# Four-layer conditioned transformer trunk with feed-forward halves and three mixer kinds

A Trainium2 kernel in Tile, and a series of changes to it. Each change is traced through the code, then its result is given.

`run` walks a plan of twelve stages: each layer has an `ffn`, a mixer (`diff`, `rwkv` or `slide`) and a second `ffn`, and the activations stay on chip as eight `x` tiles. `load` brings a weight unit in by DMA and splits it into a high and a low part, and `mm3` adds three matmuls of such parts into PSUM. PSUM has four tags, "psa" to "psd", of two banks each, while `ada_unit` prepares the shift, scale and gate tiles for the stages ahead. In the mixers each head or unit is a generator, and `step` advances all active ones by one `yield`, so that the code interleaves their work. Tile derives every semaphore from the tile accesses, and the slots of each tag bound how far the engines run ahead.

## The inputs

The reference program's inputs, by name, type and shape:

~~~text
x: float32 [1, 256, 1024]
c: float32 [1, 1024]
norm_g: float32 [4, 3, 1024]
ada_w: float32 [4, 1024, 9216]
ada_b: float32 [4, 9216]
ffn_w_in: float32 [4, 2, 1024, 5632]
ffn_w_out: float32 [4, 2, 2816, 1024]
da_w_qkv: float32 [2, 1024, 3072]
da_w_o: float32 [2, 1024, 1024]
da_q_norm_g: float32 [2, 64]
da_k_norm_g: float32 [2, 64]
da_lambda: float32 [2, 4, 64]
da_subln_g: float32 [2, 128]
rw_mu: float32 [1, 6, 1024]
rw_w_rkv: float32 [1, 3, 1024, 1024]
rw_w_o: float32 [1, 1024, 1024]
rw_decay_w0: float32 [1, 1024]
rw_decay_w1: float32 [1, 1024, 64]
rw_decay_w2: float32 [1, 64, 1024]
rw_iclr_a0: float32 [1, 1024]
rw_iclr_a1: float32 [1, 1024, 64]
rw_iclr_a2: float32 [1, 64, 1024]
rw_gate_g1: float32 [1, 1024, 160]
rw_gate_g2: float32 [1, 160, 1024]
rw_k_k: float32 [1, 1024]
rw_k_a: float32 [1, 1024]
rw_r_k: float32 [1, 16, 64]
rw_lnx_g: float32 [1, 1024]
rw_lnx_b: float32 [1, 1024]
sw_w_qkv: float32 [1, 1024, 1280]
sw_w_o: float32 [1, 1024, 1024]
sw_q_norm_g: float32 [1, 64]
sw_k_norm_g: float32 [1, 64]
sw_sinks: float32 [1, 16]
~~~

## The kernel

This version passes the check below. Parts that the changes do not touch are left out, as marked.

~~~python
import math
from contextlib import ExitStack
import numpy as np
import concourse.bass as bass
from concourse import mybir
F32 = mybir.dt.float32
F32R = mybir.dt.float32r
I32 = mybir.dt.int32
AF = mybir.ActivationFunctionType
ALU = mybir.AluOpType
AX = mybir.AxisListType
P = 128
D = 1024
T = 256
ND = 8
DEPTH = 4
DFF = 2816
NPAIR = DFF // 256
NEG = -1e30
EXPM05 = math.exp(-0.5)
def lambda_init(layer):
    return 0.8 - 0.6 * math.exp(-0.3 * layer)
VEC = {}
def _vec_layout():
    off = 0
    def put(name, n):
        nonlocal off
        VEC[name] = (off, n)
        off += n
# ... lines 30 to 41 left out
NVEC = _vec_layout()
CON = {}
def _const_layout():
    off = 0
    for name, n in (("ident", 128), ("ones", 128), ("bo", 128), ("abo", 128), ("mask", 640), ("zmask", 256),
                    ("lev", 6 * 128), ("reset", 256)):
        CON[name] = (off, n)
        off += n
    return off
NCON = _const_layout()
def _constants():
    c = np.zeros((P, NCON), np.float32)
    def put(name, a):
        o, n = CON[name]
        c[:, o:o + n] = a
# ... lines 57 to 74 left out
def _cols(v):
    v = np.asarray(v)
    n = v.size // D
    return v.reshape(n, ND, P).transpose(2, 0, 1).reshape(P, n * ND)
def _swap(w):
    s = w.shape
    return w.reshape(s[:-1] + (s[-1] // P, 2, 64))[..., ::-1, :].reshape(s)
def _colunits(w):
    n = w.shape[1] // 256
    return np.ascontiguousarray(w.reshape(ND, P, n, 256).transpose(2, 1, 0, 3).reshape(n, P, 2048))
def _rowunits(w):
    n = w.shape[0] // 256
    return np.ascontiguousarray(w.reshape(n, 2, P, D).transpose(0, 2, 1, 3).reshape(n, P, 2048))
# ... lines 88 to 93 left out
    def put(name, a):
        off, n = VEC[name]
        v[:, off:off + n] = a
# ... lines 97 to 148 left out
_INS = ["xT", "cb", "vec", "con", "lam", "ada", "ffi", "ffo", "daqk", "dav", "dao", "swqk", "swv", "swo", "rwr", "rwo",
        "rwl1", "rwl1b", "rwl2"]
FULL = [(l, s) for l in range(DEPTH) for s in range(3)]
class Trunk:
    def __init__(self, tc, ctx, aps, plan):
        self.tc, self.nc, self.A, self.plan = tc, tc.nc, aps, plan
        e = ctx.enter_context
        self.cst = e(tc.tile_pool(name="cst", bufs=1))
        self.xp = e(tc.tile_pool(name="xp", bufs=9))
        self.sm = e(tc.tile_pool(name="sm", bufs=2))
        self.nrm = e(tc.tile_pool(name="nrm", bufs=2))
        self.hp = e(tc.tile_pool(name="hp", bufs=10))
        self.sl = e(tc.tile_pool(name="sl", bufs=4))
        self.pp = e(tc.tile_pool(name="pp", bufs=2, space=bass.MemoryType.PSUM))
        self.adp = None
        self.uid = 0
    def n(self, s):
        self.uid += 1
        return f"{s}_{self.uid}"
    def ps(self, tag):
        return self.pp.tile([P, 512], F32, tag="ps" + tag, name=self.n("ps" + tag))
    def slab(self, tag, shape=(P, 2048), dtype=F32):
        return self.sl.tile(list(shape), dtype, tag=tag, name=self.n(tag))
    def load(self, src, cols=2048):
        nc = self.nc
        raw = self.slab("raw")
        hi = self.slab("hi", dtype=F32R)
        lo = self.slab("lo", dtype=F32R)
        nc.sync.dma_start(raw[:, :cols], src)
        for o in range(0, cols, 1024):
            sl = slice(o, min(o + 1024, cols))
            nc.scalar.copy(hi[:, sl], raw[:, sl])
            nc.vector.tensor_tensor(lo[:, sl], raw[:, sl], hi[:, sl].bitcast(F32), op=ALU.subtract)
        return hi, lo
    def mm3(self, out, whi, wlo, ahi, alo, start, stop):
        nc = self.nc
        nc.tensor.matmul(out, whi, ahi, start=start, stop=False, skip_group_check=True)
        nc.tensor.matmul(out, whi, alo, start=False, stop=False, skip_group_check=True)
        nc.tensor.matmul(out, wlo, ahi, start=False, stop=stop, skip_group_check=True)
    def setup(self):
        nc, A = self.nc, self.A
        cb = self.cst.tile([P, D], F32, name="cb")
        nc.scalar.dma_start(cb, A["cb"])
        self.cond = cb
        nc.scalar.activation(cb, cb, AF.Silu)
        self.vec = self.cst.tile([P, NVEC], F32, name="vec")
        nc.scalar.dma_start(self.vec, A["vec"])
        self.con = self.cst.tile([P, NCON], F32, name="con")
        o = CON["abo"][0]
        nc.scalar.dma_start(self.con[:, :o], A["con"][:, :o])
        self.x = []
        for d in range(ND):
            t = self.xp.tile([P, T], F32, tag="x", name=self.n("x"))
            nc.scalar.dma_start(t, A["xT"][:, d * T:(d + 1) * T])
            self.x.append(t)
        self.con_rest = o
        self.mods, self.mods_p = {}, {}
        self.ada_q = []
        for l, s in self.plan:
            self.ada_q += [(l, 3 * s + m, u) for u in range(4) for m in range(2)]
            self.ada_q += [(l, 3 * s + 2, u) for u in range(4)]
        self.ada_raw = {}
    def c(self, name):
        o, n = CON[name]
        return self.con[:, o:o + n]
    def v(self, name, i=0):
        o, n = VEC[name]
        return self.vec[:, o + i:o + i + 1]
    def ada_unit(self):
# ... lines 218 to 221 left out
        if self.adp is not None:
            w = self.adp.tile([P, 2048], F32, tag="ada", name=self.n("ada"))
# ... lines 224 to 226 left out
        if u == 0:
            self.ada_raw[(l, m)] = self.sm.tile([P, ND], F32, tag="modr", bufs=5, name=self.n("modr"))
# ... lines 229 to 234 left out
        if u == 0:
            self.mods_p[(l, m)] = self.sm.tile([P, ND], F32, tag="mod", bufs=12, name=self.n("mod"))
        first = l * 3 + m // 3 == self.plan[0][0] * 3 + self.plan[0][1] and m % 3 < 2
        lo, hi = (2 * u, 2 * u + 2) if first else (0, ND)
        if first or u == 3:
            o = VEC["ada_b"][0] + l * 72 + m * 8
            b = self.vec[:, o + lo:o + hi]
            t, raw = self.mods_p[(l, m)][:, lo:hi], raw[:, lo:hi]
            kind, s = m % 3, m // 3
            if kind == 0:
                nc.vector.tensor_tensor(t, raw, b, op=ALU.add)
            elif kind == 1:
                nc.vector.tensor_tensor(raw, raw, b, op=ALU.add)
                o = VEC["norm_g"][0] + (l * 3 + s) * 8
                nc.vector.scalar_tensor_tensor(t, raw, 1.0, self.vec[:, o + lo:o + hi], op0=ALU.add, op1=ALU.mult)
            else:
                nc.vector.tensor_tensor(t, raw, b, op=ALU.add)
                if s != 1:
                    nc.vector.tensor_scalar_mul(t, t, 0.5)
        if u == 3:
            self.mods[(l, m)] = self.mods_p[(l, m)]
    def ada(self, n):
        for _ in range(n):
            self.ada_unit()
    def pump(self, l, n):
        self.acc_p += self.rate[(l, 1)] / n
        k = int(self.acc_p + 1e-6)
        self.acc_p -= k
        self.ada(k)
    def mod(self, l, m):
        while (l, m) not in self.mods:
            self.ada_unit()
        return self.mods[(l, m)]
    def rsqrt(self, ps, n, scale, eps, pool, floor=None):
        nc = self.nc
        w = n * 32
        t = pool.tile([P, w], F32, tag=f"rsq{n}", name=self.n("rsqt"))
        nc.vector.transpose(t, ps)
        m = self.sm.tile([P, n], F32, tag=f"rm{n}", bufs=3, name=self.n("rm"))
        first = t.rearrange("p (j q) -> p j q", q=32)[:, :, 0]
        if floor is None:
            nc.vector.tensor_scalar(m, first, scale, eps, op0=ALU.mult, op1=ALU.add)
        else:
            nc.vector.tensor_scalar(m, first, scale, floor, op0=ALU.mult, op1=ALU.max)
        y = self.sm.tile([P, n], F32, tag=f"ry{n}", bufs=3, name=self.n("ry"))
        u = self.sm.tile([P, n], F32, tag=f"ru{n}", bufs=3, name=self.n("ru"))
        nc.vector.tensor_scalar(y.bitcast(I32), m.bitcast(I32), 1, None, op0=ALU.logical_shift_right)
        nc.vector.tensor_scalar(y.bitcast(I32), y.bitcast(I32), -1, 0x5f3759df, op0=ALU.mult, op1=ALU.add)
        for _ in range(3):
            nc.vector.tensor_tensor(u, y, y, op=ALU.mult)
            nc.vector.scalar_tensor_tensor(u, u, -0.5, m, op0=ALU.mult, op1=ALU.mult)
            nc.vector.scalar_tensor_tensor(y, u, 1.5, y, op0=ALU.add, op1=ALU.mult)
        r = pool.tile([P, w], F32, tag=f"rsq{n}", name=self.n("rsq"))
        nc.vector.transpose(r, y.unsqueeze(2).to_broadcast([P, n, 32]))
        return r
    def stat_begin(self):
        self.ssum = None
    def stat_add(self, d):
        nc = self.nc
        sq = self.nrm.tile([P, T], F32, tag="sq", bufs=2, name=self.n("sq"))
        nc.scalar.activation(sq, self.x[d], AF.Square)
        if d == 0:
            self.ssum = sq
        elif d < ND - 1:
            s = self.nrm.tile([P, T], F32, tag="ssum", name=self.n("ssum"))
            nc.gpsimd.tensor_tensor(s, self.ssum, sq, op=ALU.add)
            self.ssum = s
        else:
            ps = self.ps("c")
            nc.tensor.matmul(ps[:, :T], self.c("ones"), self.ssum, start=True, stop=False)
            nc.tensor.matmul(ps[:, :T], self.c("ones"), sq, start=False, stop=True)
            self.stat = ps
    def rstd(self):
        return self.rsqrt(self.stat[:, :T], 8, 1.0 / D, 1e-6, self.nrm)
    def pre(self, d, nxt):
# ... lines 310 to 312 left out
        if d == 0:
            ss = self.sm.tile([P, 2, ND, 2], F32R, tag="shs", bufs=1, name=self.n("shs"))
            nc.gpsimd.memset(ss.bitcast(F32), 0.0)
            nc.scalar.copy(ss[:, 0, :, 0], sh)
            nc.vector.tensor_tensor(ss[:, 1, :, 0], sh, ss[:, 0, :, 0].bitcast(F32), op=ALU.subtract)
            self.shs = ss
            self.xh = []
        h = self.hp.tile([P, 2, T + 2], F32R, tag="h", name=self.n("xh"))
        nc.scalar.activation(h[:, 0, :T], self.x[d], AF.Copy, scale=a[:, d:d + 1])
        nc.vector.scalar_tensor_tensor(h[:, 1, :T], self.x[d], a[:, d:d + 1], h[:, 0, :T].bitcast(F32), op0=ALU.mult,
                                       op1=ALU.subtract)
        nc.gpsimd.tensor_copy(h[:, :, T:], self.shs[:, :, d])
        self.xh.append(h)
    def make_h(self, l, s, tp, keep=False):
        nc = self.nc
        sh = self.mod(l, 3 * s)
        a = self.mod(l, 3 * s + 1)
        r = self.rs = self.rstd()
        hs = []
        for d in range(ND):
            ac, sc = a[:, d:d + 1], sh[:, d:d + 1]
            if keep:
                t = tp.tile([P, T], F32, tag="hfk", bufs=ND, name=self.n("hfk"))
                nc.vector.scalar_tensor_tensor(t, self.x[d], ac, r, op0=ALU.mult, op1=ALU.mult)
                nc.scalar.activation(t, t, AF.Identity, bias=sc)
                hs.append(t)
                continue
            t = tp.tile([P, T], F32, tag="t1", bufs=self.t1, name=self.n("xr"))
            nc.vector.scalar_tensor_tensor(t, self.x[d], ac, r, op0=ALU.mult, op1=ALU.mult)
            h = self.hp.tile([P, 2, T + 2], F32R, tag="h", name=self.n("h"))
            nc.scalar.activation(h[:, 0, :T], t, AF.Identity, bias=sc)
            nc.vector.scalar_tensor_tensor(h[:, 1, :T], t, sc, h[:, 0, :T].bitcast(F32), op0=ALU.add,
                                           op1=ALU.subtract)
            hs.append(h[:, :, :T])
        return hs
    def first_four(self, w, hs, tag):
        banks = [self.ps("a"), self.ps("a"), self.ps(tag), self.ps(tag)]
        src, n = (self.xh, T + 2) if self.xh else (hs, T)
        for k, fs in [(k, (0, 1, 2)) for k in range(ND)] + [(k, (3,)) for k in range(ND)]:
            for f in fs:
                self.project(w[f // 2], 2, src, [banks[f // 2 * 2][:, :n], banks[f // 2 * 2 + 1][:, :n]], ks=(k,),
                             fs=(f % 2,), own=True)
        raw = bool(self.xh)
        self.xh = None
        return banks, raw
    def unraw(self, bank, out, tag="ub"):
        nc = self.nc
        b = self.sm.tile([P, 1], F32, tag=tag, bufs=4, name=self.n(tag))
        nc.scalar.copy(b, bank[:, T:T + 1])
        nc.vector.tensor_tensor(out, bank[:, :T], self.rs, op=ALU.mult)
        return b
    def split(self, pool, tag, bufs, src, sbuf=True):
        nc = self.nc
        w = T + 2 if tag == "h" else T
        t = pool.tile([P, 2, w], F32R, tag=tag, bufs=bufs, name=self.n(tag))[:, :, :T]
        nc.scalar.copy(t[:, 0], src)
        nc.vector.tensor_tensor(t[:, 1], src, t[:, 0].bitcast(F32), op=ALU.subtract)
        return t
    def accs(self):
        c = [self.ps("c"), self.ps("c")]
        return c + [self.ps("b"), self.ps("b")]
    def out_part(self, acc, w, acts, first, last, ds):
        hi = w[0].rearrange("p (k c) -> p k c", k=2)
        lo = w[1].rearrange("p (k c) -> p k c", k=2)
        for d in ds:
            o = acc[d // 2][:, (d % 2) * T:(d % 2 + 1) * T]
            for f in range(2):
                cs = slice(d * P, (d + 1) * P)
                self.mm3(o, hi[:, f, cs], lo[:, f, cs], acts[f][0], acts[f][1],
                         start=(first and f == 0 and d % 2 == 0), stop=(last and f == 1))
    def out_last(self, acc, w, acts, gate, first=False):
        for d in range(0, ND, 2):
            self.out_part(acc, w, acts, first, True, (d, d + 1))
            self.residual(acc, d, gate)
            self.residual(acc, d + 1, gate)
    def residual(self, acc, d, gate):
        nc = self.nc
        t = self.xp.tile([P, T], F32, tag="x", name=self.n("x"))
        nc.vector.scalar_tensor_tensor(t, acc[d // 2][:, (d % 2) * T:(d % 2 + 1) * T], gate[:, d:d + 1], self.x[d],
                                       op0=ALU.mult, op1=ALU.add)
        self.x[d] = t
        if self.nxt is not None:
            self.stat_add(d)
            if not (self.nxt[1] == 1 and self.nxt[0] % 3 == 1):
                self.pre(d, self.nxt)
    def project(self, w, u, hs, out, korder=False, ks=range(ND), fs=None, own=False):
        hi = w[0].rearrange("p (k c) -> p k c", k=ND)
        lo = w[1].rearrange("p (k c) -> p k c", k=ND)
        fs = range(u) if fs is None else fs
        korder = korder or len(ks) == 1
        for k, f in ([(k, f) for k in ks for f in fs] if korder else [(k, f) for f in fs for k in ks]):
            cs = slice(f * P, (f + 1) * P)
            self.mm3(out[f], hi[:, k, cs], lo[:, k, cs], hs[k][:, 0], hs[k][:, 1], start=(k == 0 and (own or f == 0)), stop=(k == ND - 1))
    def load_rest(self):
        o = self.con_rest
        if o:
            self.nc.scalar.dma_start(self.con[:, o:], self.A["con"][:, o:])
            self.con_rest = 0
    def ffn(self, l, s):
        nc, A = self.nc, self.A
        half = 0 if s == 0 else 1
        base = (l * 2 + half) * NPAIR
        self.t1 = 4
        with ExitStack() as c:
            hp = c.enter_context(self.tc.tile_pool(name=self.n("fh"), bufs=1))
            self.adp = c.enter_context(self.tc.tile_pool(name=self.n("ad"), bufs=2))
            hs = None
            gs, wos = {}, {}
            acc = None
            pump = 0.0
            for j in range(NPAIR + 1):
                if j == 2:
                    self.load_rest()
                if j < NPAIR:
                    wg = self.load(A["ffi"][(base + j) * 2])
                    wu = self.load(A["ffi"][(base + j) * 2 + 1])
                    if j:
                        wos[j - 1] = self.load(A["ffo"][base + j - 1])
                    pump += self.rate[(l, s)] / NPAIR
                    k = int(pump)
                    pump -= k
                    self.ada(k)
                    g = hp.tile([P, 2, 2, T], F32R, tag="g", bufs=2, name=self.n("g"))
                    sil = hp.tile([P, 512], F32, tag="sil", bufs=2, name=self.n("sil"))
                    gf = hp.tile([P, 512], F32, tag="gf", bufs=2, name=self.n("gf"))
                    if j == 0:
                        hs = self.make_h(l, s, hp)
                        banks, raw = self.first_four((wg, wu), hs, "d")
                        for f in range(2):
                            fs = slice(f * T, (f + 1) * T)
                            bg, bu = banks[f], banks[2 + f]
                            if raw:
                                cg = self.unraw(bg, sil[:, fs])
                                cu = self.unraw(bu, gf[:, fs])
                                nc.scalar.activation(sil[:, fs], sil[:, fs], AF.Silu, bias=cg)
                                nc.vector.scalar_tensor_tensor(gf[:, fs], gf[:, fs], cu, sil[:, fs], op0=ALU.add,
                                                               op1=ALU.mult)
                            else:
                                nc.scalar.activation(sil[:, fs], bg[:, :T], AF.Silu)
                                nc.vector.tensor_tensor(gf[:, fs], sil[:, fs], bu[:, :T], op=ALU.mult)
                    else:
                        tag = "a" if j % 2 else "d"
                        pg, pu = self.ps(tag), self.ps(tag)
                        if j == 1:
                            for k in range(ND):
                                self.project(wg, 2, hs, [pg[:, :T], pg[:, T:]], ks=(k,))
                                self.project(wu, 2, hs, [pu[:, :T], pu[:, T:]], ks=(k,))
                        else:
                            self.project(wg, 2, hs, [pg[:, :T], pg[:, T:]])
                            self.project(wu, 2, hs, [pu[:, :T], pu[:, T:]])
                        nc.scalar.activation(sil, pg, AF.Silu)
                        nc.vector.tensor_tensor(gf, sil, pu, op=ALU.mult)
# ... lines 465 to 467 left out
                    gs[j] = g
                else:
                    wos[j - 1] = self.load(A["ffo"][base + j - 1])
                if j > 0:
                    i = j - 1
                    if acc is None:
                        acc = self.accs()
                    g = gs.pop(i)
                    acts = [(g[:, 0, f], g[:, 1, f]) for f in range(2)]
                    if i == NPAIR - 1:
                        self.out_last(acc, wos.pop(i), acts, self.mod(l, 3 * s + 2))
                    else:
                        self.out_part(acc, wos.pop(i), acts, i == 0, False, range(ND))
            self.adp = None
    def scores(self, mp, qp, kn, mask):
        nc = self.nc
        s = mp.tile([P, 2, 384], F32, tag="s", bufs=2, name=self.n("s"))
        for c in range(2):
            ps = self.ps("a")
            nc.tensor.matmul(ps[:, 0:128], qp[:, c, 0:128], kn[:, 0:128], start=True, stop=True)
            nc.tensor.matmul(ps[:, 128:384], qp[:, c, 128:256], kn, start=True, stop=True)
            nc.vector.tensor_tensor(s[:, c], ps[:, :384], mask, op=ALU.add)
        mx = self.sm.tile([P, 2, 2], F32, tag="mx", bufs=3, name=self.n("mx"))
        nc.vector.tensor_reduce(mx[:, 0], s[:, :, 0:128], axis=AX.X, op=ALU.max)
        nc.vector.tensor_reduce(mx[:, 1], s[:, :, 128:384], axis=AX.X, op=ALU.max)
        return s, mx
    def probT(self, mp, attn):
        nc = self.nc
        pt = self.ps("d")
        for b in range(3):
            nc.tensor.transpose(pt[:, b * P:(b + 1) * P], attn[:, b * P:(b + 1) * P], self.c("ident"))
        sb = mp.tile([P, 384], F32, tag="pt", bufs=self.npt, name=self.n("pt"))
        nc.scalar.copy(sb, pt[:, :384])
        return sb
    def qknorm(self, mp, parts, n):
        nc = self.nc
        sq = mp.tile([P, n * 32], F32, tag="sqt", bufs=2, name=self.n("qsq"))
        for i, p in enumerate(parts):
            nc.scalar.activation(sq[:, i * T:(i + 1) * T], p, AF.Square)
        st = self.ps("d")
        nc.tensor.matmul(st[:, :n * 32], self.c("bo"), sq, start=True, stop=True)
        return self.rsqrt(st[:, :n * 32], n, 1.0, 1e-6, mp)
    def zero_tiles(self, pool, shape, tag, n):
        r = []
        for _ in range(n):
            t = pool.tile(shape, F32, tag=tag, bufs=n, name=self.n(tag))
            self.nc.gpsimd.memset(t, 0.0)
            r.append(t)
        return r
    @staticmethod
    def step(active):
        for g in list(active):
            if next(g, None) is None:
                active.remove(g)
    def finish_mixer(self, l, units, outs, active, lag):
        ws = [self.load(u) for u in units]
        acts = lambda p: [(outs[2 * p + f][:, 0], outs[2 * p + f][:, 1]) for f in range(2)]
        c = [self.ps("c"), self.ps("c")]
        b = None
        for part in range(2):
            for p in range(3):
                while len(outs) < 2 * p + 2:
                    self.step(active)
                if part == 1 and b is None:
                    b = [self.ps("b"), self.ps("b")]
                self.out_part(c + (b or []), ws[p], acts(p), p == 0, False, range(4 * part, 4 * part + 4))
                self.step(active)
        while active:
            self.step(active)
        self.out_last(c + b, ws[3], acts(3), self.mod(l, 5))
    def diff(self, l):
        nc, A = self.nc, self.A
        j = l // 3
        li = lambda_init(l)
        self.t1, self.npt = 7, 2
        with ExitStack() as c:
            mp = c.enter_context(self.tc.tile_pool(name=self.n("da"), bufs=2))
            qpads = self.zero_tiles(mp, [P, 2, T], "qp", 3)
            self.load_rest()
            lamt = mp.tile([P, 256], F32, tag="sqt", bufs=2, name=self.n("lam"))
            nc.sync.dma_start(lamt, A["lam"][j])
            lam = lamt.rearrange("p (a b c) -> p a b c", a=2, b=2)
            pr = mp.tile([P, 2, 64], F32, tag="sqt", bufs=2, name=self.n("lpr"))
            nc.vector.tensor_tensor(pr, lam[:, :, 0], lam[:, :, 1], op=ALU.mult)
            ls = self.sm.tile([P, 2], F32, tag="ls", name=self.n("ls"))
            nc.vector.tensor_reduce(ls, pr, axis=AX.X, op=ALU.add)
            nc.scalar.activation(ls, ls, AF.Exp)
            nlam = self.sm.tile([P, 1], F32, tag="nlam", name=self.n("nlam"))
            nc.vector.scalar_tensor_tensor(nlam, ls[:, 1:2], -li, ls[:, 0:1], op0=ALU.add, op1=ALU.subtract)
            subg = self.sm.tile([P, 1], F32, tag="subg", name=self.n("subg"))
            nc.vector.tensor_scalar_mul(subg, self.v("dasub", j), 1.0 - li)
            hs = self.make_h(l, 1, mp)
            outs, active, vss = [], [], {}
            def head(h, qs, ks, raw):
                if raw:
                    sb = mp.tile([P, 512], F32, tag="qk", bufs=2, name=self.n("qk"))
                    for i, b in enumerate((qs, ks)):
                        o = sb[:, i * T:(i + 1) * T]
                        cb = self.unraw(b, o)
                        nc.scalar.activation(o, o, AF.Identity, bias=cb)
                    qs, ks = sb[:, :T], sb[:, T:]
                r = self.qknorm(mp, (qs, ks), 16)
                qp = qpads[h % 3]
                for cc in range(2):
                    ps_ = slice(cc * 64, cc * 64 + 64)
                    nc.vector.scalar_tensor_tensor(qp[ps_, cc], qs[ps_], self.v("daqg", j)[ps_], r[ps_, :T],
                                                   op0=ALU.mult, op1=ALU.mult)
                kn = mp.tile([P, T], F32, tag="t1", bufs=self.t1, name=self.n("kn"))
                nc.vector.scalar_tensor_tensor(kn, ks, self.v("dakg", j), r[:, T:], op0=ALU.mult,
                                               op1=ALU.mult)
                for _ in range(2):
                    yield 1
                s, mx = self.scores(mp, qp, kn, self.c("mask")[:, 0:384])
                nm = self.sm.tile([P, 2, 2], F32, tag="nm", bufs=3, name=self.n("nm"))
                nc.vector.tensor_scalar_mul(nm, mx, -0.125)
                sums = self.sm.tile([P, 2, 2], F32, tag="sums", bufs=3, name=self.n("sums"))
                for cc in range(2):
                    for q, sl in ((0, slice(0, 128)), (1, slice(128, 384))):
                        nc.scalar.activation(s[:, cc, sl], s[:, cc, sl], AF.Exp, scale=0.125,
                                             bias=nm[:, q, cc:cc + 1], accum_out=sums[:, q, cc:cc + 1])
                rs = self.sm.tile([P, 2, 2], F32, tag="rs", bufs=3, name=self.n("rs"))
                nc.vector.reciprocal(rs, sums)
                nc.vector.tensor_scalar_mul(rs[:, :, 1], rs[:, :, 1], nlam)
                for q, sl in ((0, slice(0, 128)), (1, slice(128, 384))):
                    nc.vector.tensor_scalar_mul(s[:, 1, sl], s[:, 1, sl], rs[:, q, 1:2])
                    nc.vector.scalar_tensor_tensor(s[:, 0, sl], s[:, 0, sl], rs[:, q, 0:1], s[:, 1, sl],
                                                   op0=ALU.mult, op1=ALU.add)
                for _ in range(2):
                    yield 1
                pt = self.probT(mp, s[:, 0])
                yield 1
                ob = self.ps("d")
                vs = vss[h // 2]
                es = slice((h % 2) * P, (h % 2 + 1) * P)
                nc.tensor.matmul(ob[:, :T], vs[:, 0, es], pt[:, :T], start=True, stop=False, skip_group_check=True)
                nc.tensor.matmul(ob[:, P:T], vs[:, 1, es], pt[:, T:], start=False, stop=True, skip_group_check=True)
                on = mp.tile([P, T], F32, tag="t1", bufs=self.t1, name=self.n("on"))
                nc.scalar.copy(on, ob[:, :T])
                sq = mp.tile([P, T], F32, tag="osq", bufs=2, name=self.n("osq"))
                nc.scalar.activation(sq, ob[:, :T], AF.Square)
                yield 1
                st = self.ps("d")
                nc.tensor.matmul(st[:, :T], self.c("ones"), sq, start=True, stop=True)
                r2 = self.rsqrt(st[:, :T], 8, 1.0 / P, 1e-5, mp)
                nc.vector.scalar_tensor_tensor(on, on, subg, r2, op0=ALU.mult, op1=ALU.mult)
                outs.append(self.split(mp, "o", ND, on))
            for h in range(ND):
                if h == 0:
                    ws = [self.load(A["daqk"][j * ND + i]) for i in range(2)]
                    banks, raw = self.first_four(ws, hs, "b")
                    for i in range(2):
                        active.append(head(i, banks[2 * i][:, :T + 2 * raw], banks[2 * i + 1][:, :T + 2 * raw], raw))
                        self.step(active)
                elif h > 1:
                    w = self.load(A["daqk"][j * ND + h])
                    bank = self.ps("b")
                    for f in range(2):
                        self.project(w, 2, hs, [bank[:, :T], bank[:, T:]], fs=(f,))
                        self.step(active)
                    active.append(head(h, bank[:, :T], bank[:, T:], False))
                    self.step(active)
                if h % 2 == 0:
                    wv = self.load(A["dav"][j * 4 + h // 2])
                    vh, vl = (t.rearrange("p (k c) -> p k c", k=ND) for t in wv)
                    vb = self.ps("b")
                    first = True
                    for tt in range(2):
                        ts = slice(tt * P, (tt + 1) * P)
                        o = vb[:, tt * T:(tt + 1) * T]
                        for k in range(ND):
                            self.mm3(o, hs[k][:, 0, ts], hs[k][:, 1, ts], vh[:, k], vl[:, k], start=first,
                                     stop=(k == ND - 1))
                            first = False
                        self.step(active)
                    vs = mp.tile([P, 2, T], F32, tag="v", bufs=2, name=self.n("v"))
                    nc.scalar.copy(vs, vb.rearrange("p (t e) -> p t e", t=2))
                    vss[h // 2] = vs
                self.pump(l, ND)
            self.finish_mixer(l, [A["dao"][j * 4 + p] for p in range(4)], outs, active, 6)
    def slide(self, l):
        nc, A = self.nc, self.A
        self.t1, self.npt = 6, 4
        with ExitStack() as c:
            mp = c.enter_context(self.tc.tile_pool(name=self.n("sw"), bufs=2))
            qpads = self.zero_tiles(mp, [P, 2, T], "qp", 4)
            hs = self.make_h(l, 1, mp)
            ws = [self.load(A["swqk"][i]) for i in range(2)]
            banks, raw = self.first_four(ws, hs, "b")
            first = []
            for i in range(2):
                sb = mp.tile([P, 512], F32, tag="qk", bufs=2, name=self.n("qk"))
                for f in range(2):
                    o = sb[:, f * T:(f + 1) * T]
                    if raw:
                        cb = self.unraw(banks[2 * i + f], o)
                        nc.scalar.activation(o, o, AF.Identity, bias=cb)
                    else:
                        nc.scalar.copy(o, banks[2 * i + f][:, :T])
                first.append((sb[:, :T], sb[:, T:]))
            r = self.qknorm(mp, first[0], 16)
            kn = mp.tile([P, 2, T], F32, tag="kns", bufs=1, name=self.n("kns"))
            for g in range(2):
                nc.vector.scalar_tensor_tensor(kn[:, g], first[0][g], self.v("swkg"), r[:, g * T:(g + 1) * T],
                                               op0=ALU.mult, op1=ALU.mult)
            wv = self.load(A["swv"], 1024)
            vh, vl = (t[:, :1024].rearrange("p (k c) -> p k c", k=ND) for t in wv)
            vb = self.ps("b")
            for k in range(ND):
                self.mm3(vb[:, :T], vh[:, k], vl[:, k], hs[k][:, 0], hs[k][:, 1], start=(k == 0), stop=(k == ND - 1))
            vf = mp.tile([P, T], F32, tag="t1", bufs=self.t1, name=self.n("vf"))
            nc.scalar.copy(vf, vb[:, :T])
            vs = mp.tile([P, 2, P], F32, tag="vs", bufs=1, name=self.n("vs"))
            outs, active = [], []
            def vtok():
                yield 1
                vt = self.ps("d")
                for tt in range(2):
                    nc.tensor.transpose(vt[:, tt * P:(tt + 1) * P], vf[:, tt * P:(tt + 1) * P], self.c("ident"))
                nc.scalar.copy(vs, vt[:, :T].rearrange("p (t e) -> p t e", t=2))
            def heads(ft, src, r):
# ... lines 688 to 697 left out
                nm = self.sm.tile([P, 2, 2], F32, tag="nm", bufs=3, name=self.n("nm"))
                sums = self.sm.tile([P, 2, 2], F32, tag="sums", bufs=3, name=self.n("sums"))
                es = self.sm.tile([P, 2, 2], F32, tag="es", bufs=3, name=self.n("es"))
# ... lines 701 to 710 left out
                rs = self.sm.tile([P, 2, 2], F32, tag="rs", bufs=3, name=self.n("rs"))
# ... lines 712 to 730 left out
            for u in range(4):
# ... lines 732 to 740 left out
                self.pump(l, 4)
                def unit(u=u, src=src):
                    r = self.qknorm(mp, src, 16)
                    yield 1
# ... lines 745 to 758 left out
    def rwkv(self, l):
        nc, A = self.nc, self.A
        self.t1 = 4
        with ExitStack() as c0:
            rp = c0.enter_context(self.tc.tile_pool(name=self.n("rk"), bufs=1))
            lw2 = rp.tile([P, 3, D], F32, name=self.n("lw2"))
            lr = rp.tile([P, 4, T], F32, name=self.n("lr"))
            hw = rp.tile([P, 16], F32, name=self.n("hw"))
# ... lines 767 to 770 left out
            with ExitStack() as c:
                ap = c.enter_context(self.tc.tile_pool(name=self.n("ra"), bufs=1))
# ... lines 773 to 775 left out
                def mixed(i, d, bufs=3):
                    t = ap.tile([P, T], F32, tag="mix", bufs=bufs, name=self.n("mix"))
                    nc.vector.scalar_tensor_tensor(t, xx[d], self.v("mu", i * 8 + d), hf[d], op0=ALU.mult,
                                                   op1=ALU.add)
                    return t
                rkv = []
                for i in range(3):
                    ms = []
                    for d in range(ND):
                        if i == 0:
                            t = ap.tile([P, T], F32, tag="xx", bufs=ND, name=self.n("xx"))
# ... lines 787 to 798 left out
                    if i == 0:
                        l1 = self.slab("raw")
                        nc.sync.dma_start(l1, A["rwl1"])
                        l1b = ap.tile([P, T], F32, name=self.n("l1b"))
# ... lines 803 to 826 left out
    def rw_core(self, c, l, rkv, lw2, lr, hw):
        nc, A = self.nc, self.A
        bp = c.enter_context(self.tc.tile_pool(name=self.n("rb"), bufs=2))
        f1 = lambda tag, bufs=1: bp.tile([P, T], F32, tag=tag, bufs=bufs, name=self.n(tag))
# ... lines 831 to 841 left out
        def tile_gen(d):
# ... lines 843 to 863 left out
            pf = bp.tile([P, 4, 65], F32, tag="pf", bufs=2, name=self.n("pf"))
# ... lines 865 to 908 left out
            def zlev(i):
                t = zl0 if i % 2 else zl1
                nc.gpsimd.tensor_tensor(t, zb[:, :, 0], lev[:, i].unsqueeze(1).to_broadcast([P, 4, P]), op=ALU.mult)
                return t
# ... lines 913 to 936 left out
            vt = bp.tile([P, 2, P], F32, tag="vt", bufs=1, name=self.n("vt"))
# ... lines 938 to 1004 left out
            S = None
            for ch in range(3):
# ... lines 1007 to 1009 left out
                Sn = bp.tile([P, P], F32, tag="S", bufs=3, name=self.n("S"))
                nc.vector.scalar_tensor_tensor(Sn, hb[:, ch * P:(ch + 1) * P], pf[:, ch, 64:65], self.c("abo"),
                                               op0=ALU.mult, op1=ALU.mult)
                S = Sn
# ... lines 1014 to 1016 left out
                nc.tensor.matmul(sb[:, :P], S, qq[:, th * P:(th + 1) * P], start=True, stop=True)
                cs = slice(ch * 64 + 64, ch * 64 + 128)
                nc.vector.tensor_tensor(oo[:, cs], oo[:, cs], sb[:, cc * 64:cc * 64 + 64], op=ALU.add)
            yield 1
            pm = self.ps("d")
            nc.tensor.matmul(pm[:, :T], self.c("bo"), oo, start=True, stop=True)
            nc.vector.tensor_tensor(oo, oo, pm[:, :T], op=ALU.subtract)
            sq = f1("gsq")
            nc.scalar.activation(sq, oo, AF.Square)
            yield 1
            pv = self.ps("d")
            nc.tensor.matmul(pv[:, :T], self.c("bo"), sq, start=True, stop=True)
            rn = self.rsqrt(pv[:, :T], 8, 1.0, 64e-5, bp)
            nc.vector.scalar_tensor_tensor(oo, oo, self.v("lnxg", d), rn, op0=ALU.mult, op1=ALU.mult)
# ... lines 1031 to 1038 left out
            outs.append(self.split(self.hp, "h", 10, oo))
        active = []
        for d in range(ND):
            active.append(tile_gen(d))
            for _ in range(self.rw_lag):
                self.step(active)
            self.pump(l, 20)
        self.finish_mixer(l, [A["rwo"][p] for p in range(4)], outs, active, 6)
    def run(self):
        nc, A = self.nc, self.A
        self.acc_p, self.rw_lag = 0.0, 14
        mix = {0: 8, 1: 20, 2: 8}
        self.rate = {(l, s): (mix[l % 3] if s == 1 else 12) for l in range(DEPTH) for s in range(3)}
        self.setup()
        for d in range(ND):
            self.stat_add(d)
        self.xh = None
        for i, (l, s) in enumerate(self.plan):
            self.nxt = self.plan[i + 1] if i + 1 < len(self.plan) else None
            if s != 1:
                self.ffn(l, s)
            else:
                (self.diff, self.rwkv, self.slide)[l % 3](l)
        for d in range(ND):
            nc.sync.dma_start(A["out"][:, d * T:(d + 1) * T], self.x[d])
def body(tc, aps, plan=FULL):
    with ExitStack() as ctx:
        Trunk(tc, ctx, aps, plan).run()
def kernel(**inputs):
# ... lines 1068 to 1073 left out
    for name in _INS:
        a = np.ascontiguousarray(data[name])
        arrays[f"in_{name}_dram"] = a
        aps[name] = nc.dram_tensor(f"in_{name}_dram", a.shape, mybir.dt.from_np(a.dtype), kind="ExternalInput").ap()
    aps["out"] = nc.dram_tensor("out_0_dram", (P, ND * T), F32, kind="ExternalOutput").ap()
# ... lines 1079 to 1084 left out
~~~

## The check

Each version is built for the chip and then run in the instruction-level simulator with its race detector on. The run must end, and the outputs must be finite and agree with the reference within bounds. A version can fail by a data race (a PSUM bank conflict among them), a semaphore race, a deadlock, NaN or inf, wrong values, a read of memory that it has not written, or a refusal by the build. The simulator fills memory that was never written with NaN and refuses most reads of bytes that still belong to an earlier tile. Tile gives a tile its slot at its first write; tiles of one tag take their slots in the order in which the code first writes them, while other ready work may be reordered; a deadlock over slots is found when the kernel is built.

## Change 1, to the kernel above

~~~diff
--- before.py
+++ after.py
@@ -603,7 +603,7 @@
                 nc.tensor.matmul(ob[:, P:T], vs[:, 1, es], pt[:, T:], start=False, stop=True, skip_group_check=True)
                 on = mp.tile([P, T], F32, tag="t1", bufs=self.t1, name=self.n("on"))
                 nc.scalar.copy(on, ob[:, :T])
-                sq = mp.tile([P, T], F32, tag="osq", bufs=2, name=self.n("osq"))
+                sq = mp.tile([P, T], F32, tag="sqt", bufs=2, name=self.n("osq"))
                 nc.scalar.activation(sq, ob[:, :T], AF.Square)
                 yield 1
                 st = self.ps("d")
@@ -617,7 +617,7 @@
                     banks, raw = self.first_four(ws, hs, "b")
                     for i in range(2):
                         active.append(head(i, banks[2 * i][:, :T + 2 * raw], banks[2 * i + 1][:, :T + 2 * raw], raw))
-                        self.step(active)
+                        self.step(active[-1:])
                 elif h > 1:
                     w = self.load(A["daqk"][j * ND + h])
                     bank = self.ps("b")
~~~

In `diff`, the change moves the `sq` tile of `head` from tag "osq" to tag "sqt", shared with `qknorm`, and steps only the newest generator when the first two heads start. Two things are to be checked: whether heads 0 and 1, advancing together, fit the two slots each of "s" and "pt", and whether every "sqt" slot is released without waiting on a later "psd" tile that needs it.

A `head` takes seven `next` calls. `s` is written by `scores` in the third and last read by `probT` in the fifth; `pt` is written in the fifth and read in the sixth. After `self.step(active[-1:])` heads 0 and 1 stand at one call each, so they write these tiles in pairs, two per tag. Head 2's `scores` runs two calls after their sixth, so both tags fit.

The two `tt` steps bring both heads to three calls, and the two `f` steps at `h == 2` to five. The step after head 2 is appended runs both sixth calls, then head 2's first. Head 0's `sq` takes one "sqt" slot, head 1's `sq` the other, and the `sq` in head 2's `qknorm` has none.

Head 0's `sq` is freed only by the matmul into `st` in its seventh call, one step later; head 1's likewise. Those `st` are "psd" tiles, behind the `st` of head 2's `qknorm` in tag order. That earlier `st` is written by a matmul reading the `sq` without a slot. The circle is closed.

Verdict: it deadlocks.

Result: the version deadlocked.

~~~text
DeadlockException: Deadlock detected!
Tile shs_848_6299 (needed by I-6300, InstMemset from kernel.py::315) is waiting for a slot of tag 'shs' of pool 'sm' (bufs=1); all of that tag's slots are held by shs_611_4124.
Tile qsq_368_2816 (needed by I-2817, InstActivation from kernel.py::506) is waiting for a slot of tag 'sqt' of pool 'da_269' (bufs=2); all of that tag's slots are held by osq_364_2807, osq_367_2814.
Tile psb_424_3094 (needed by I-3095, InstMatmult from kernel.py::185) is waiting for a slot of tag 'psb' of pool 'pp' (bufs=2); all of that tag's slots are held by psb_357_2741, psb_406_2991.
Tile hi_521_3592 (needed by I-3595, InstTensorCopy from kernel.py::180) is waiting for a slot of tag 'hi' of pool 'sl' (bufs=4); all of that tag's slots are held by hi_422_3087, hi_448_3223, hi_468_3327, hi_495_3456.
[cut]
~~~

## Change 2, to the kernel above

~~~diff
--- before.py
+++ after.py
@@ -272,18 +272,19 @@
         nc.vector.transpose(t, ps)
         m = self.sm.tile([P, n], F32, tag=f"rm{n}", bufs=3, name=self.n("rm"))
         first = t.rearrange("p (j q) -> p j q", q=32)[:, :, 0]
+        g = nc.gpsimd
         if floor is None:
-            nc.vector.tensor_scalar(m, first, scale, eps, op0=ALU.mult, op1=ALU.add)
+            g.tensor_scalar(m, first, scale, eps, op0=ALU.mult, op1=ALU.add)
         else:
-            nc.vector.tensor_scalar(m, first, scale, floor, op0=ALU.mult, op1=ALU.max)
+            g.tensor_scalar(m, first, scale, floor, op0=ALU.mult, op1=ALU.max)
         y = self.sm.tile([P, n], F32, tag=f"ry{n}", bufs=3, name=self.n("ry"))
         u = self.sm.tile([P, n], F32, tag=f"ru{n}", bufs=3, name=self.n("ru"))
-        nc.vector.tensor_scalar(y.bitcast(I32), m.bitcast(I32), 1, None, op0=ALU.logical_shift_right)
-        nc.vector.tensor_scalar(y.bitcast(I32), y.bitcast(I32), -1, 0x5f3759df, op0=ALU.mult, op1=ALU.add)
+        g.tensor_scalar(y.bitcast(I32), m.bitcast(I32), -0.5, float(0x5f3759df), op0=ALU.mult, op1=ALU.add)
         for _ in range(3):
-            nc.vector.tensor_tensor(u, y, y, op=ALU.mult)
-            nc.vector.scalar_tensor_tensor(u, u, -0.5, m, op0=ALU.mult, op1=ALU.mult)
-            nc.vector.scalar_tensor_tensor(y, u, 1.5, y, op0=ALU.add, op1=ALU.mult)
+            g.tensor_tensor(u, y, y, op=ALU.mult)
+            g.tensor_tensor(u, u, m, op=ALU.mult)
+            g.tensor_scalar(u, u, -0.5, 1.5, op0=ALU.mult, op1=ALU.add)
+            g.tensor_tensor(y, u, y, op=ALU.mult)
         r = pool.tile([P, w], F32, tag=f"rsq{n}", name=self.n("rsq"))
         nc.vector.transpose(r, y.unsqueeze(2).to_broadcast([P, n, 32]))
         return r
~~~

The change moves the small arithmetic in `rsqrt` from the Vector engine to GpSimd, folds the shift and the integer multiply-add of the seed into one scaled add, and splits the fused Newton steps. Two things are to be checked: whether the seed written to `y.bitcast(I32)` is close enough for three Newton steps to converge, and whether every operand handed to `nc.gpsimd` lies in SBUF.

`m` is a scaled mean square plus `eps`, or is raised to `floor`, so its bits are a positive integer. Halving by `-0.5` differs from the one-bit shift by at most half a unit. The GPSIMD page of the Trainium skill says that the ordinary elementwise path computes in fp32; there, words near 2^30 round by at most 64 units, so the seed moves by under 200 of the 2^23 units in an octave. The seed formula is itself within about 3.5 percent. A Newton step squares the error times 1.5: 0.035, 1.8e-3, 5e-6, then fp32 rounding. The four split operations still form `y * (1.5 - 0.5 * m * y * y)`.

The PSUM argument `ps` is read by `nc.vector.transpose(t, ps)`, which stays on the Vector engine. `t` comes from `pool`, which the printed callers set to `self.nrm`, `mp` or `bp`, and `m`, `y` and `u` come from `self.sm`; none of these pools names PSUM. `first` is a view of `t`. Every GpSimd operand is in SBUF, and the tracked accesses to `t` and `y` order the two engines.

Verdict: it passes the check.

Result: the version passed the check.

## Change 3, on top of change 2

~~~diff
--- before.py
+++ after.py
@@ -175,8 +175,8 @@
         hi = self.slab("hi", dtype=F32R)
         lo = self.slab("lo", dtype=F32R)
         nc.sync.dma_start(raw[:, :cols], src)
-        for o in range(0, cols, 1024):
-            sl = slice(o, min(o + 1024, cols))
+        for o in range(0, cols, self.chunk):
+            sl = slice(o, min(o + self.chunk, cols))
             nc.scalar.copy(hi[:, sl], raw[:, sl])
             nc.vector.tensor_tensor(lo[:, sl], raw[:, sl], hi[:, sl].bitcast(F32), op=ALU.subtract)
         return hi, lo
@@ -429,8 +429,8 @@
                     wu = self.load(A["ffi"][(base + j) * 2 + 1])
                     if j:
                         wos[j - 1] = self.load(A["ffo"][base + j - 1])
-                    pump += self.rate[(l, s)] / NPAIR
-                    k = int(pump)
+                    pump += self.rate[(l, s)] / 8 if 1 < j < 10 else 0
+                    k = int(pump + 1e-6)
                     pump -= k
                     self.ada(k)
                     g = hp.tile([P, 2, 2, T], F32R, tag="g", bufs=2, name=self.n("g"))
@@ -452,7 +452,7 @@
                                 nc.scalar.activation(sil[:, fs], bg[:, :T], AF.Silu)
                                 nc.vector.tensor_tensor(gf[:, fs], sil[:, fs], bu[:, :T], op=ALU.mult)
                     else:
-                        tag = "a" if j % 2 else "d"
+                        tag = "b" if j == 1 else "d" if j % 2 else "a"
                         pg, pu = self.ps(tag), self.ps(tag)
                         if j == 1:
                             for k in range(ND):
@@ -604,7 +604,7 @@
                 nc.tensor.matmul(ob[:, P:T], vs[:, 1, es], pt[:, T:], start=False, stop=True, skip_group_check=True)
                 on = mp.tile([P, T], F32, tag="t1", bufs=self.t1, name=self.n("on"))
                 nc.scalar.copy(on, ob[:, :T])
-                sq = mp.tile([P, T], F32, tag="osq", bufs=2, name=self.n("osq"))
+                sq = mp.tile([P, T], F32, tag="sqt", bufs=2, name=self.n("osq"))
                 nc.scalar.activation(sq, ob[:, :T], AF.Square)
                 yield 1
                 st = self.ps("d")
@@ -1047,7 +1047,7 @@
         self.finish_mixer(l, [A["rwo"][p] for p in range(4)], outs, active, 6)
     def run(self):
         nc, A = self.nc, self.A
-        self.acc_p, self.rw_lag = 0.0, 14
+        self.acc_p, self.rw_lag, self.chunk = 0.0, 14, 512
         mix = {0: 8, 1: 20, 2: 8}
         self.rate = {(l, s): (mix[l % 3] if s == 1 else 12) for l in range(DEPTH) for s in range(3)}
         self.setup()
~~~

The change splits weights in `load` by `self.chunk`, pumps `ada` only in middle `ffn` passes, reassigns the PSUM tags from `j == 1` on, and puts the `sq` of `head` in "sqt". Two things are to be checked: whether `pg` and `pu` at `j == 1` release "psb" before `accs` needs it, and whether "sqt" slots free in the order that staggered heads write them.

At `j == 1` `pg` and `pu` take both "psb" slots. Their readers are `nc.scalar.activation(sil, pg, AF.Silu)` and `nc.vector.tensor_tensor(gf, sil, pu, op=ALU.mult)`, which write the second of two "sil" and two "gf" slots and depend on no accumulator. `self.accs()` follows in the code, and its "psb" banks are first written by `out_part` for `d` from 4 to 7. The earlier "psb" owners are read by `residual`, which the statistic behind `make_h` already needs. So "psb" passes on in code order.

A `head` writes its `sq` in its sixth `next` call and reads it into `st` in its seventh. Head 0 gets two calls before the `tt` steps and head 1 one. At `h == 2` the two `f` steps bring them to six and five calls. The next step runs head 0's seventh, head 1's sixth and head 2's first. Head 0's `sq` is thus read before head 1's is written, and `qknorm` finds one slot held. Later heads start at least three calls apart, so each "sqt" write meets at most one unread tile.

Verdict: it passes the check.

Result: the version passed the check.

## Change 4, to the kernel above

~~~diff
--- before.py
+++ after.py
@@ -175,8 +175,8 @@
         hi = self.slab("hi", dtype=F32R)
         lo = self.slab("lo", dtype=F32R)
         nc.sync.dma_start(raw[:, :cols], src)
-        for o in range(0, cols, 1024):
-            sl = slice(o, min(o + 1024, cols))
+        for o in range(0, cols, self.chunk):
+            sl = slice(o, min(o + self.chunk, cols))
             nc.scalar.copy(hi[:, sl], raw[:, sl])
             nc.vector.tensor_tensor(lo[:, sl], raw[:, sl], hi[:, sl].bitcast(F32), op=ALU.subtract)
         return hi, lo
@@ -428,8 +428,8 @@
                     wu = self.load(A["ffi"][(base + j) * 2 + 1])
                     if j:
                         wos[j - 1] = self.load(A["ffo"][base + j - 1])
-                    pump += self.rate[(l, s)] / NPAIR
-                    k = int(pump)
+                    pump += self.rate[(l, s)] / 8 if 1 < j < 10 else 0
+                    k = int(pump + 1e-6)
                     pump -= k
                     self.ada(k)
                     g = hp.tile([P, 2, 2, T], F32R, tag="g", bufs=2, name=self.n("g"))
@@ -451,7 +451,7 @@
                                 nc.scalar.activation(sil[:, fs], bg[:, :T], AF.Silu)
                                 nc.vector.tensor_tensor(gf[:, fs], sil[:, fs], bu[:, :T], op=ALU.mult)
                     else:
-                        tag = "a" if j % 2 else "d"
+                        tag = "b" if j == 1 else "d" if j % 2 else "a"
                         pg, pu = self.ps(tag), self.ps(tag)
                         if j == 1:
                             for k in range(ND):
@@ -1046,7 +1046,7 @@
         self.finish_mixer(l, [A["rwo"][p] for p in range(4)], outs, active, 6)
     def run(self):
         nc, A = self.nc, self.A
-        self.acc_p, self.rw_lag = 0.0, 14
+        self.acc_p, self.rw_lag, self.chunk = 0.0, 14, 512
         mix = {0: 8, 1: 20, 2: 8}
         self.rate = {(l, s): (mix[l % 3] if s == 1 else 12) for l in range(DEPTH) for s in range(3)}
         self.setup()
~~~

The change splits weights in `load` by `self.chunk`, set to 512, confines the `ada` pumping in `ffn` to passes 2 through 9, and gives `pg` and `pu` tag "b" at `j == 1` and swapped tags afterwards. Two things are to be checked: whether `mods` entries exist and "mod" slots suffice under the new pacing, and whether "psb" is released by `pg` and `pu` before `accs` needs it.

An `ffn` stage has rate 12, so `pump` gains 1.5 at each `j` from 2 to 9 and `k` alternates 1 and 2, twelve units in all. `ada_q` holds twelve units per stage: eight for shift and scale, then four for the gate. `mod` loops on `self.ada_unit()` while its key is missing, so an entry exists whenever it returns. With rates 12, 8 and 20 the queue ends at most 16 units beyond the running stage: one full stage and four of the eight shift and scale units of another. With the stage's own three that is at most 8 tiles against 12 "mod" slots.

At `j == 1` `pg` and `pu` fill "psb". The `Silu` activation reads `pg` and the multiply into `gf` reads `pu`; `sil` and `gf` each have a second slot free, and neither read involves `acc`. `accs` is called later, and `out_part` first writes its "psb" pair for `d` from 4 to 7. Passes 2 and 3 take "psa" and "psd", whose `first_four` banks are read at `j == 0`. In `load`, four chunks of 512 cover 2048 columns.

Verdict: it passes the check.

Result: the version passed the check.

## Change 5, on top of change 3

~~~diff
--- before.py
+++ after.py
@@ -604,7 +604,7 @@
                 nc.tensor.matmul(ob[:, P:T], vs[:, 1, es], pt[:, T:], start=False, stop=True, skip_group_check=True)
                 on = mp.tile([P, T], F32, tag="t1", bufs=self.t1, name=self.n("on"))
                 nc.scalar.copy(on, ob[:, :T])
-                sq = mp.tile([P, T], F32, tag="sqt", bufs=2, name=self.n("osq"))
+                sq = mp.tile([P, T], F32, tag="osq", bufs=2, name=self.n("osq"))
                 nc.scalar.activation(sq, ob[:, :T], AF.Square)
                 yield 1
                 st = self.ps("d")
~~~

The change gives the `sq` tile of `head` in `diff` its own tag "osq" with two slots, where it shared "sqt" with `qknorm` and the lambda tiles. Two things are to be checked: whether the `mp` pool with the two added slots still fits in SBUF beside the other open pools, and whether an "osq" slot is always released before a later head's `sq` needs it.

In KiB per partition, `mp` holds "qp" 6, "sqt" 4, "t1" 7, "qk" 4, "rsq16" 4, "rsq8" 2, "s" 6, "pt" 3, "osq" 2, "o" 16 and "v" 4, which is 58. Beside it stand `sl` 96, `hp` 20.2, `xp` 9, `nrm` 6, and in `cst` `cb` 4 and `con` 9.5, in all 202.7 of the 208 that the SBUF page of the Trainium skill gives as usable. The rest is `vec` and the narrow `sm` tiles. The kernel printed at the top requests this same 58 beside the same pools, and neither diff since alters another tile's shape or `bufs=`. The pool fits.

"osq" is written only in a head's sixth `next` call and read by the matmul into `st` in its seventh, one step later. Head 0 runs one call ahead of head 1, so its read precedes head 1's write in the same step. Later heads start three calls or more apart. At most one `sq` is unread when the next is written, against two slots. The `sq` of `qknorm`, alone in "sqt" with the lambda tiles, is read in the call that writes it.

Verdict: it passes the check.

Result: the version passed the check.

## Change 6, to the kernel above

~~~diff
--- before.py
+++ after.py
@@ -345,13 +345,12 @@
                                            op1=ALU.subtract)
             hs.append(h[:, :, :T])
         return hs
-    def first_four(self, w, hs, tag):
-        banks = [self.ps("a"), self.ps("a"), self.ps(tag), self.ps(tag)]
+    def first_four(self, w, hs):
+        banks = [self.ps("a"), self.ps("a"), self.ps("d"), self.ps("d")]
         src, n = (self.xh, T + 2) if self.xh else (hs, T)
-        for k, fs in [(k, (0, 1, 2)) for k in range(ND)] + [(k, (3,)) for k in range(ND)]:
-            for f in fs:
-                self.project(w[f // 2], 2, src, [banks[f // 2 * 2][:, :n], banks[f // 2 * 2 + 1][:, :n]], ks=(k,),
-                             fs=(f % 2,), own=True)
+        for k in range(ND):
+            for u in range(2):
+                self.project(w[u], 2, src, [banks[2 * u][:, :n], banks[2 * u + 1][:, :n]], ks=(k,), own=True)
         raw = bool(self.xh)
         self.xh = None
         return banks, raw
@@ -437,7 +436,7 @@
                     gf = hp.tile([P, 512], F32, tag="gf", bufs=2, name=self.n("gf"))
                     if j == 0:
                         hs = self.make_h(l, s, hp)
-                        banks, raw = self.first_four((wg, wu), hs, "d")
+                        banks, raw = self.first_four((wg, wu), hs)
                         for f in range(2):
                             fs = slice(f * T, (f + 1) * T)
                             bg, bu = banks[f], banks[2 + f]
@@ -539,7 +538,7 @@
         nc, A = self.nc, self.A
         j = l // 3
         li = lambda_init(l)
-        self.t1, self.npt = 7, 2
+        self.t1, self.npt = 8, 2
         with ExitStack() as c:
             mp = c.enter_context(self.tc.tile_pool(name=self.n("da"), bufs=2))
             qpads = self.zero_tiles(mp, [P, 2, T], "qp", 3)
@@ -603,7 +602,7 @@
                 nc.tensor.matmul(ob[:, P:T], vs[:, 1, es], pt[:, T:], start=False, stop=True, skip_group_check=True)
                 on = mp.tile([P, T], F32, tag="t1", bufs=self.t1, name=self.n("on"))
                 nc.scalar.copy(on, ob[:, :T])
-                sq = mp.tile([P, T], F32, tag="osq", bufs=2, name=self.n("osq"))
+                sq = mp.tile([P, T], F32, tag="sqt", bufs=2, name=self.n("osq"))
                 nc.scalar.activation(sq, ob[:, :T], AF.Square)
                 yield 1
                 st = self.ps("d")
@@ -614,10 +613,10 @@
             for h in range(ND):
                 if h == 0:
                     ws = [self.load(A["daqk"][j * ND + i]) for i in range(2)]
-                    banks, raw = self.first_four(ws, hs, "b")
+                    banks, raw = self.first_four(ws, hs)
                     for i in range(2):
                         active.append(head(i, banks[2 * i][:, :T + 2 * raw], banks[2 * i + 1][:, :T + 2 * raw], raw))
-                        self.step(active)
+                        self.step(active[-1:])
                 elif h > 1:
                     w = self.load(A["daqk"][j * ND + h])
                     bank = self.ps("b")
@@ -652,7 +651,7 @@
             qpads = self.zero_tiles(mp, [P, 2, T], "qp", 4)
             hs = self.make_h(l, 1, mp)
             ws = [self.load(A["swqk"][i]) for i in range(2)]
-            banks, raw = self.first_four(ws, hs, "b")
+            banks, raw = self.first_four(ws, hs)
             first = []
             for i in range(2):
                 sb = mp.tile([P, 512], F32, tag="qk", bufs=2, name=self.n("qk"))
~~~

The change makes `first_four` always take "a" and "d" banks in plain `k` order, raises `t1` to 8 in `diff`, moves the `sq` of `head` to "sqt", and starts the first two heads level. Two things are to be checked: whether head 0's `qknorm` can get a "psd" bank while `banks` holds both, and whether "sqt" slots of heads 0 and 1 free before head 2's `qknorm` needs one.

`banks` holds two "psa" tiles, which go to head 0, and both "psd" slots, which go to head 1. In `FULL` an `ffn` precedes each `diff` and its `residual` calls `pre`, so `self.xh` is filled and `raw` is true. Head 1's two `unraw` calls copy its banks into `sb`, the second "qk" slot, with four "ub" slots for the four calls of both heads. None of these reads needs head 0's `st`, so they run as ready work, and "psd" frees for head 0's `qknorm`.

With `self.step(active[-1:])` both heads have made one `next` call; two `tt` steps and two `f` steps make five. The step that starts head 2 runs both sixth calls first, and their `sq` tiles fill the two "sqt" slots. The `sq` of head 2's `qknorm` then finds none.

Each held `sq` is freed by the matmul into `st` in its head's seventh call. Those "psd" tiles stand behind the `st` of head 2's `qknorm` in tag order, and that one is written from the `sq` still waiting for a slot. Nothing in the ring can move.

Verdict: it deadlocks.

Result: the version deadlocked.

~~~text
DeadlockException: Deadlock detected!
Tile shs_848_6299 (needed by I-6300, InstMemset from kernel.py::315) is waiting for a slot of tag 'shs' of pool 'sm' (bufs=1); all of that tag's slots are held by shs_611_4124.
Tile psb_424_3094 (needed by I-3095, InstMatmult from kernel.py::185) is waiting for a slot of tag 'psb' of pool 'pp' (bufs=2); all of that tag's slots are held by psb_357_2741, psb_406_2991.
Tile hi_521_3592 (needed by I-3595, InstTensorCopy from kernel.py::180) is waiting for a slot of tag 'hi' of pool 'sl' (bufs=4); all of that tag's slots are held by hi_422_3087, hi_448_3223, hi_468_3327, hi_495_3456.
Tile raw_569_3836 (needed by I-3839, InstDMACopy from kernel.py::177) is waiting for a slot of tag 'raw' of pool 'sl' (bufs=4); all of that tag's slots are held by raw_520_3591, raw_538_3693, raw_563_3820, raw_566_3828.
[cut]
~~~
